# A change to a kernel

A Trainium2 kernel in raw Bass. Each change is traced through the code before it is run; then its result is given, and at the end why.

## The inputs

From the reference program:

~~~python
D_MODEL = 1024
BATCH = 1
SEQ = 256
DEPTH = 1
RET_HEADS = 8
RET_DK = 64
RET_DV = 128
RET_CHUNK = 128
ROPE_BASE = 10000.0
SB_HEADS = 8
SB_DH = 64
SB_BLOCK = 128
PEER_HEADS = 8
N_KEYS = 128
N_EXPERTS = N_KEYS * N_KEYS
PEER_TOPK = 16
PEER_DKEY = 256
PEER_CHUNK = 128
EPS = 1e-6
RET_QK = RET_HEADS * RET_DK
RET_V = RET_HEADS * RET_DV
SB_W = SB_HEADS * SB_DH
IN_SIZES = (RET_QK, RET_QK, RET_V, RET_V, SB_W, SB_W, SB_W, D_MODEL, D_MODEL)
IN_WIDTH = sum(IN_SIZES)
DEPTH_2 = 2
CHUNK = 64
N_MIXERS = 2
N_A_LAYERS = (DEPTH_2 + 1) // 2
N_B_LAYERS = DEPTH_2 // 2
SGU_CHUNK = 2 * CHUNK
SGU_HALF = D_MODEL
SGU_GROUPS = 16
SGU_GROUP_DIM = SGU_HALF // SGU_GROUPS
RWKV_HEAD_DIM = 64
RWKV_HEADS = D_MODEL // RWKV_HEAD_DIM
DECAY_LORA = 64
AAA_LORA = 64
GATE_LORA = 160
GN_EPS = 64e-5
N_SHIFT_MIX = 6
FFN_DIM = 2816
CONV_WIDTH = 3
RMS_EPS = 1e-6
_drawn_inputs = setup_inputs
def setup_inputs(seed=0):
    out = dict(first_inputs(seed))
    for name, value in second_inputs(seed + 1).items():
        if name != "x":
            out[name + "_2"] = value
    return out
def setup_inputs(seed=0):
    import zlib
    import numpy as np
    out = dict(_drawn_inputs(seed))
    spreads = {}
    factors = {'ret_k_norm': 2.995,
     'ret_group_norm': 2.78,
     'sb_q_norm': 3.978,
     'sb_k_norm': 4.257,
     'sgu_b_in_2': 3.666,
     'sgu_g_v_2': 5.213,
     'rwkv_w1_2': 8.0,
     'rwkv_w2_2': 8.0,
     'rwkv_a0_2': 3.331,
     'rwkv_a1_2': 8.0,
     'rwkv_a2_2': 8.0,
     'rwkv_k_k_2': 3.266,
     'rwkv_ln_w_2': 3.01,
     'rwkv_ln_b_2': 7.784,
     'ffn_conv_b_2': 3.216}
    for name, (base, spread) in spreads.items():
        noise = np.random.default_rng([zlib.crc32(name.encode()), seed]).standard_normal(out[name].shape)
        drawn = base * np.exp(spread * noise) if base else spread * noise
        out[name] = __import__('jax').numpy.asarray(drawn.astype(out[name].dtype))
    for name, factor in factors.items():
        out[name] = (out[name] * factor).astype(out[name].dtype)
    return out
~~~

## The kernel

This version passes the check below. Parts that the changes do not touch are left out, as marked.

~~~python
import numpy as np
import concourse.bass as bass
from concourse import mybir
P = 128
D = 1024
KT = D // P
SEQ = 256
TC = SEQ // P
HEADS = 8
DK = 64
DV = 128
N_KEYS = 128
TOPK = 16
SLOTS = HEADS * TOPK
F = 2816
FBLOCKS = F // 256
# ... lines 17 to 34 left out
CONST_AT = {}
# ... lines 36 to 50 left out
UNIT_W = 2048
RAW_SLOTS = 5
HI_SLOTS = 3
# ... lines 54 to 62 left out
SPLIT_UNITS = [n for n in range(N_UNITS) if n not in WHOLE_UNITS]
# ... lines 64 to 68 left out
SLOT_OF = [n % RAW_SLOTS if n < UNIT_AT["LORA1"] else (n - UNIT_AT["LORA1"]) % RAW_SLOTS for n in range(N_UNITS)]
# ... lines 70 to 76 left out
        self.at = {}
        self.next = 0
        self.held = set()
    def hold(self, names):
        self.held = {self.at[n][0] for n in names}
    def take(self, name, fills=1):
        while self.next in self.held:
            self.next = (self.next + 1) % 8
        b = self.next
        self.next = (b + 1) % 8
        self.fills[b] += fills
        self.at[name] = (b, self.uses[b], self.fills[b])
# ... lines 89 to 101 left out
def build(nc, d_x, d_const, d_param, d_rows, d_ring, d_k12, d_u, d_v, d_up, d_down, d_brow, d_final, d_out, upto=99):
    plan = BankPlan()
    sems = {}
    def S(name):
        if name not in sems:
            sems[name] = nc.alloc_semaphore(name)
        return sems[name]
    base = (nc.sbuf_base + 31) // 32 * 32
    total = (nc.sbuf_base + nc.sbuf_bytes_remaining - base) // 4
    def view(name, at, shape, dt=F32):
        return nc.alloc_sbuf_tensor_at(name, [P] + list(shape), dt, offset=base + 4 * at)
    at = 0
# ... lines 114 to 129 left out
    XT_AT = at - KT * SEQ
# ... lines 131 to 135 left out
    RING_AT = at
    SLOT_W = 2 * UNIT_W
# ... lines 138 to 142 left out
    ARENA_AT = RING_AT + (RAW_SLOTS + HI_SLOTS) * UNIT_W
# ... lines 144 to 146 left out
    DECAY_AT = CONST_AT["decay"][0]
# ... lines 148 to 150 left out
    def col(name, j, n=1):
        a = PARAM_AT[name] + j
        return param[:, a:a + n]
# ... lines 154 to 168 left out
    x_hi = view("x_hi", XT_AT, [KT, SEQ], F32R)
# ... lines 170 to 204 left out
    assert RING_AT + HALF_TILES * SEQ == ARENA_AT and a <= U_AT
# ... lines 206 to 211 left out
    x_lo = view("x_lo", DECAY_AT, [KT, SEQ], F32R)
# ... lines 213 to 221 left out
    a_hi = [view(f"a_hi{i}", XT_AT + SEQ * i, [SEQ], F32R) for i in range(2)]
    a_hi_f = [t[:, :].bitcast(F32) for t in a_hi]
    a_lo = [view(f"a_lo{i}", XT_AT + 512 + SEQ * i, [SEQ], F32R) for i in range(2)]
# ... lines 225 to 228 left out
    uT = view("uT", ARENA_AT, [KT, SEQ])
    vv = view("vv", ARENA_AT + 2048, [TC, D])
    y_lo = view("y_lo", ARENA_AT + 4096, [KT, SEQ], F32R)
    y_hi = view("y_hi", ARENA_AT + 6144, [KT, SEQ], F32R)
    x_lo_sgu = view("x_lo_sgu", ARENA_AT + 10240, [KT, SEQ], F32R)
    sq_junk = view("sq_junk", ARENA_AT + 6144, [TC, D])
    ws = view("ws", ARENA_AT + 8192, [16, P])
    acc = view("acc", ARENA_AT, [2, 4, SEQ])
    gate = view("gate", ARENA_AT + 2048, [2, 2, SEQ])
# ... lines 238 to 244 stand in the diff
    assert first_slots == [[2, 3], [0, 1]]
    up_tensors = lambda name, dt: [[[view(f"{name}{l}{i}{v}", raw_at[up_slots[l][2 * i + v]], [KT, 256], dt) for v in range(2)] for i in range(2)] for l in range(2)]
    up_raw, up_lo = up_tensors("up_raw", F32), up_tensors("up_lo", F32R)
    up_hi = [[view(f"up_hi{i}{v}", ARENA_AT + 8192 + SLOT_W * i + HALF_UP * v, [KT, 256], F32R) for v in range(2)] for i in range(2)]
# ... lines 249 to 255 left out
    def unit(name, n, shape=(KT, SEQ), dt=F32):
        return view(name, ARENA_AT + 2048 * n, list(shape), dt)
# ... lines 258 to 272 left out
    clT = view("clT", DECAY_AT, [KT, SEQ])
    starts = view("starts", BROW_AT, [KT * SEQ])
    decT = clT
    incT = view("incT", XT_AT, [KT, SEQ])
# ... lines 277 to 281 left out
    MX_AT, SG_AT = ARENA_AT + 2048, ARENA_AT + 2048 * 9
# ... lines 283 to 318 left out
    PS = [nc.alloc_psum_tensor(f"bank{b}", [P, 512], F32) for b in range(8)]
# ... lines 320 to 336 left out
    def drain(name, ins):
        ins.then_inc(drained[plan.at[name][0]], 1)
# ... lines 339 to 347 left out
    def wait_x(eng, i, c, j):
        if i == 0:
            eng.wait_ge(S(f"x{c}_loaded"), 16)
        elif i % 2:
            wait_drained(eng, ({1: "wo", 3: "so", 5: "wo2"}[i], j, c))
# ... lines 353 to 371 left out
    with nc.Block() as block:
        @block.tensor
        def _(pe):
# ... lines 375 to 380 left out
            def full(name, ins):
                ins.then_inc(filled[plan.at[name][0]], 1)
# ... lines 383 to 385 left out
            def parts(n, kt):
                h = SPLIT_UNITS.index(n)
                hi, lo = (w[:, :].rearrange("p (k n) -> p k n", k=kt) for w in (hi_tile(h), unit_lo[SLOT_OF[n]]))
                return hi, lo, lambda: pe.wait_ge(S("unit_hi_ready"), h + 1), lambda: pe.wait_ge(S("unit_lo_ready"), h + 1)
# ... lines 390 to 406 left out
            def rows_first(name, n, x_hi_, x_lo_, i, groups):
                outs = [fill((name, 0, c)) for c in range(TC)]
                at_ = lambda x, k, c: x[:, k, c * P:(c + 1) * P]
                for g, group in enumerate(groups):
                    units = [parts(n + half, 4) for half in group]
                    for c in range(TC):
                        if c and g == 0 and i:
                            transposes_of_tokens(i, c)
                        for half, (hi, _, wait_hi, _) in zip(group, units):
# ... lines 416 to 423 left out
                    for half, (_, lo, _, wait_lo) in zip(group, units):
# ... lines 425 to 436 left out
            def rows(name, n, j, x_hi_, x_lo_, halves=2, arrived=None, tokens_last=False):
                outs = [fill((name, j, c)) for c in range(TC)]
                for half in range(halves):
                    hi, lo, wait_hi, wait_lo = parts(n + half, 4)
# ... lines 441 to 472 left out
            def cols(name, n, b, x_hi_, x_lo_, arrived=None):
                hi, lo, wait_hi, wait_lo = parts(n, KT)
# ... lines 475 to 489 left out
            def first_cols(name, n, x_hi_, x_lo_, i):
# ... lines 491 to 493 left out
                part = lambda b, m: outs[b][:, m * SEQ:(m + 1) * SEQ]
# ... lines 495 to 636 left out
            for b in range(8):
                used = plan.uses[b]
                pe.wait_ge(drained[b], used)
            def hidden(t, q, first):
# ... lines 641 to 644 left out
                hi, lo = (w.rearrange("p (k e) -> p k e", k=KT) for w in (rows_hi[q % 2][:, :], rows_lo[q][:, :]))
# ... lines 646 to 714 left out
            plan.next = 0
            transposes_of_tokens(2, 0)
            rows_first("sv", UNIT_AT["SV"], x_hi, x_lo_sgu, 2, ([0, 1],))
            pe.wait_ge(S("experts_added"), 4)
            rows("sv", UNIT_AT["SV"] + 2, 1, x_hi, x_lo_sgu)
            for b in range(4):
                cols("su", UNIT_AT["SU"] + b, b, x_hi, x_lo_sgu)
# ... lines 722 to 736 left out
            for j in range(2):
                rows("so", UNIT_AT["SOUT"] + 2 * j, j, y_hi, y_lo, arrived=None if j else y_arrived, tokens_last=j == 1)
            if upto < 6:
                return
            def cols_by_parts(name, n, b, x_hi_, x_lo_, hi_arrived, lo_arrived):
                hi, lo, wait_hi, wait_lo = parts(n, KT)
# ... lines 743 to 746 left out
                for k in range(KT):
                    hi_arrived(k)
                    for m in range(2):
                        mm(out_(m), tile(hi, k, m), x_hi_[:, k, :], start=k == 0 and m == 0, stop=False, skip_group_check=True)
                wait_lo()
                for k in range(KT):
                    for m in range(2):
                        mm(out_(m), tile(lo, k, m), x_hi_[:, k, :], start=False, stop=False, skip_group_check=True)
                for k in range(KT):
                    lo_arrived(k)
                    for m in range(2):
                        t = mm(out_(m), tile(hi, k, m), x_lo_[:, k, :], start=False, stop=k == KT - 1, skip_group_check=True)
# ... lines 759 to 765 stand in the diff
                for b in set(range(8)) - turned:
                    pe.wait_ge(drained[b], plan.uses[b])
# ... lines 768 to 808 stand in the diff
                    parts = [(h_hi, down_hi, None), (h_lo, down_hi, "h_lo_ready"), (h_hi, down_lo, "down_lo_ready")]
                    if last:
                        parts = [parts[0], parts[2], parts[1]]
                    places = [(c, b) for c in range(TC) for b in range(2)]
                    for open_ in [[p] for p in places] if last else [places]:
                        for part, (h, w, ready) in enumerate(parts):
                            if part:
                                pe.wait_ge(S(ready), n + (base_ + 1))
                            for m in range(2):
                                for c, b in open_:
                                    t = mm(PS[4 + 2 * c + b][:, :], h[s][:, m, c * P:(c + 1) * P], w[s][:, m, b * 512:(b + 1) * 512],
# ... lines 820 to 833 stand in the diff
            if upto < 7:
                return
            plan.next = 0
            transposes_of_norm(4)
            plan.hold([("xt", 4, b) for b in range(4)])
# ... lines 839 to 868 left out
            for b in range(4):
# ... lines 870 to 873 left out
                if b == 0:
# ... lines 875 to 879 left out
                    plan.hold([])
# ... lines 881 to 1056 left out
            def turned(th):
                pe.wait_ge(S("ys_ready"), 2 * th + 2)
                for b in range(2):
                    o = fill(("yt", th, b), 2)
                    ends = [None, None]
                    for j in range(4):
                        for half in range(2):
                            for par in range(2):
                                r = head(par)
                                at_ = j * P + half * RCH
                                ends[par] = mm(o[r, at_:at_ + RCH], ys[r, 2 * th + half, 4 * b + j, :], ident[r, r], start=True, stop=True)
                    full_by_heads(("yt", th, b), ends)
            def out_rows(j, c):
                o = fill(("wo2", j, c))
                for half in range(2):
                    n = UNIT_AT["WO"] + 2 * j + half
                    hi, lo, wait_hi, wait_lo = parts(n, 4)
# ... lines 1074 to 1076 left out
                    for k in range(4):
                        mm(o[:, :], tokens(yg_hi, k), hi[:, k, :], start=half == 0 and k == 0, stop=False)
                    wait_drained(pe, ("yt", c, half))
                    for k in range(4):
                        mm(o[:, :], tokens(yg_lo, k), hi[:, k, :], start=False, stop=False)
                    wait_lo()
                    for k in range(4):
                        t = mm(o[:, :], tokens(yg_hi, k), lo[:, k, :], start=False, stop=half == 1 and k == 3)
                    if half:
                        full(("wo2", j, c), t)
                    elif c == TC - 1:
                        t.then_inc(S("first_half_done"), 1)
                        halves_done[0] += 1
                        release[n] = (S("first_half_done"), halves_done[0])
                if c == TC - 1:
# ... lines 1092 to 1099 stand in the diff
        @block.sync
        def _(sp):
            def load(n, free=False):
                if BEFORE[n] is not None and not free:
                    wait_released(sp, BEFORE[n])
# ... lines 1105 to 1135 left out
            if upto >= 4:
# ... lines 1137 to 1146 left out
                for n in range(RAW_SLOTS):
# ... lines 1148 to 1150 left out
                    if upto >= 5:
                        sp.wait_ge(S("rows_used"), HALF_TILES)
                        load(UNIT_AT["SV"] + n, free=True)
                    v_rounds(rounds[n], rounds[n + 1])
            if upto >= 5:
                sp.wait_ge(S("rows_used"), N_KEYS)
                sp.dma_start(b_v[:, :], d_brow[:, 0:1024]).then_inc(S("b_v_loaded"), 16)
                sp.dma_start(b_s[:, :, :], d_brow[:, 2048:3072].rearrange("p (m t) -> p m t", m=8)).then_inc(S("b_s_loaded"), 16)
                sp.dma_start(ln_w[:, :, :], d_brow[:, 1024:1536].rearrange("p (m v) -> p m v", m=8)).then_inc(S("ln_loaded"), 16)
                sp.dma_start(ln_b[:, :, :], d_brow[:, 1536:2048].rearrange("p (m v) -> p m v", m=8)).then_inc(S("ln_loaded"), 16)
                for n in range(UNIT_AT["SV"] + RAW_SLOTS, UNIT_AT["LORA1"]):
# ... lines 1162 to 1171 stand in the diff
                        sp.wait_ge(S("down_done"), free)
                    sp.dma_start(whole(down_raw[s]), d_down[l][n].rearrange("p (m n) -> p m n", m=2)).then_inc(S(f"down{s}_loaded"), 16)
                before = UNIT_AT["WO" if l else "SOUT"]
                if l == 0:
                    wait_released(sp, UNIT_AT["WS"])
                up(0, 0, None, 0)
                wait_released(sp, before)
                up(0, 0, None, 1)
                for j in range(2):
                    wait_filled(sp, ("wo2" if l else "so", j, 1))
# ... lines 1182 to 1192 stand in the diff
                feed_loads(0)
# ... lines 1194 to 1202 stand in the diff
                for c in range(TC):
                    for j in range(2):
                        wait_drained(sp, ("v", j, c))
                sp.wait_ge(S("kk_ready"), 1)
                for c in range(NRC):
# ... lines 1208 to 1234 left out
        def _(act):
            A = nc.scalar.activation
            step = Steps(act, S("act_steps"))
            def norm_sums(i, before_last=None):
# ... lines 1239 to 1242 left out
                for n, (c, j) in enumerate(order):
# ... lines 1244 to 1247 left out
                    A(XN[:, c, w], X[:, c, w], ACT.Square, scale=1.0 / 32, accum_out=norm_ss(i, c, j)).then_inc(S("norm_ss"), 1)
                    if j:
                        act.wait_ge(S("norm_ss"), 4 * i + n + 1)
                        act.wait_ge(S("norm_ms"), 2 * i + c + 1)
                        A(norm_sd(i, c), norm_ss(i, c, 1), ACT.Sqrt, bias=norm_ss(i, c, 0)).then_inc(S("norm_sd"), 1)
            def hi_of(name, dst, gain=None):
                o = wait_filled(act, name)
                for m in range(2):
                    scale = 1.0 if gain is None else col(gain[0], gain[1] + m)
                    t = A(dst[:, m, :], o[:, m * SEQ:(m + 1) * SEQ], ACT.Copy, scale=scale)
# ... lines 1258 to 1267 stand in the diff
                while made[0] <= last:
                    n = made[0]
                    made[0] += 1
                    if n in WHOLE_UNITS:
# ... lines 1272 to 1276 left out
                    A(hi_tile(h)[:, :], unit_raw[SLOT_OF[n]][:, :], ACT.Copy).then_inc(S("unit_hi_ready"), 1)
            def copy(name, dst):
                o = wait_filled(act, name)
                drain(name, A(dst, o[:, :], ACT.Copy))
# ... lines 1281 to 1286 left out
            for j in range(N_WIN):
# ... lines 1288 to 1304 left out
                if 8 <= j <= 11:
                    for h in (2 * j - 16, 2 * j - 15):
                        o = wait_filled(act, ("ry", h))
                        drain(("ry", h), A(Y[:, :, h * DV:(h + 1) * DV], o[:, 0:256].rearrange("p (c e) -> p c e", c=TC), ACT.Copy))
                if j == 10:
                    hi_of(("sb", 0), sb_hi[:, 0:2, :])
                if j in (8, 10):
                    act.wait_ge(S("minus_abs_ready"), (j - 6) // 2)
                    step(A(SP[:, :, :], SP[:, :, :], ACT.Exp))
                    A(SP[:, :, :], SP[:, :, :], ACT.Ln, bias=C("ones")[:, 0:1]).then_inc(S("ln_ready"), 1)
# ... lines 1315 to 1341 left out
            def hidden_gelu(t, q):
                act.wait_ge(S("hidden_filled"), t + 1)
                A(table[:, t, :], PS[q % 4][:, 0:SEQ], ACT.Gelu_apprx_tanh).then_inc(S("hidden_used"), 1)
            def hidden_gelu_in_bank(t, q):
                act.wait_ge(S("hidden_filled"), t + 1)
                A(PS[q % 4][:, 0:SEQ], PS[q % 4][:, 0:SEQ], ACT.Gelu_apprx_tanh).then_inc(S("gelu_ready"), 1)
            def hidden_round(i, first=False):
                for q in range(ROWS_RING):
# ... lines 1350 to 1354 left out
                    A(rows_hi[q % 2][:, :], rows_raw[q][:, :], ACT.Copy).then_inc(S("u_hi_ready"), 1)
# ... lines 1356 to 1365 left out
            def half_round(i, in_bank=ROWS_RING):
                for q in range(ROWS_RING):
# ... lines 1368 to 1370 left out
                    A(rows_hi[q % 2][:, :], rows_raw[q][:, :], ACT.Copy).then_inc(S("u_hi_ready"), 1)
# ... lines 1372 to 1379 left out
            def output_round(i, first=False):
                for q in range(ROWS_RING):
# ... lines 1382 to 1385 left out
                    A(rows_hi[q % 2][:, :], rows_raw[q][:, :], ACT.Copy).then_inc(S("v_hi_ready"), 1)
# ... lines 1387 to 1389 left out
                    A(a_hi[q % 2][:, :], table[:, t, :], ACT.Copy).then_inc(S("a_hi_ready"), 1)
# ... lines 1391 to 1413 left out
            for b in range(4):
                o = wait_filled(act, ("su", b))
                for m in range(2):
                    t = A(uT[:, 2 * b + m, :], o[:, m * SEQ:(m + 1) * SEQ], ACT.Gelu, bias=col("b_u", 2 * b + m))
                drain(("su", b), t)
            units_ahead(UNIT_AT["SOUT"])
            for b in range(4):
# ... lines 1421 to 1423 left out
                A(y_hi[:, 2 * b:2 * b + 2, :], PS[plan.at[("sp", b)][0]][:, :], ACT.Copy).then_inc(S("y_hi_ready"), 1)
# ... lines 1425 to 1428 left out
            def feed_forward(l):
                base_ = FBLOCKS * l
                at_ = PARAM_AT[f"conv{l}"]
                before = (16 * 6 * l, 16 * 5 * l)
                def hi_up(n, s, turn, half=None):
                    for v in range(2) if half is None else (half,):
                        act.wait_ge(S(f"up{s}{v}_loaded"), turn + (before[s] + 16))
                        A(whole(up_hi[s][v]), whole(up_raw[l][s][v]), ACT.Copy).then_inc(S(f"up_hi{v}_ready"), 1)
                def hi_down(n, s, turn):
# ... lines 1438 to 1451 stand in the diff
                hi_up(0, 0, 0, 0)
                norm_sums(3 + 2 * l, lambda: hi_up(0, 0, 0, 1))
                norm_split(3 + 2 * l, f"norm_ffn{l}")
                hi_up(1, 1, 0)
# ... lines 1456 to 1462 left out
                with act.Fori(1, FBLOCKS // 2 - 1) as i:
# ... lines 1464 to 1469 left out
                block_(FBLOCKS - 3, 0, False)
                hi_up(FBLOCKS - 1, 0, 16 * (FBLOCKS // 2))
                hi_down(FBLOCKS - 2, 1, 16 * (FBLOCKS // 2 - 1))
                block_(FBLOCKS - 2, 1, False)
                hi_down(FBLOCKS - 1, 0, 16 * (FBLOCKS // 2))
                block_(FBLOCKS - 1, 0, False)
# ... lines 1476 to 1478 left out
            act.wait_ge(S("down_done"), FBLOCKS - 1)
            units_ahead(UNIT_AT["K"])
            norm_sums(4)
            for b in range(4):
                o = wait_filled(act, ("xt", 4, b))
                A(XT[:, 2 * b:2 * b + 2, :], o[:, :].rearrange("p (m t) -> p m t", m=2), ACT.Copy).then_inc(S("xt_copied"), 1)
            def mix_hi_of(name):
                _, x, _ = mixes[MIX.index(name)]
                for k in range(KT):
                    act.wait_ge(S("mix_ready"), KT * MIX.index(name) + k + 1)
                    A(splits[name][0][:, k, :], x[:, k, :], ACT.Copy, scale=col("norm_mix1", k)).then_inc(S("mx_hi_ready"), 1)
# ... lines 1490 to 1493 left out
            drain(("lora1",), A(lora[64:128, 0, :], o[64:128, 0:SEQ], ACT.Copy))
# ... lines 1495 to 1544 left out
            A(incT[:, :, :], clT[:, :, :], ACT.Exp, scale=-DECAY_SCALE).then_inc(S("exp_ready"), 1)
            act.wait_ge(S("cl_before_ready"), 1)
            A(sgT[:, :, :], sgT[:, :, :], ACT.Exp, scale=DECAY_SCALE).then_inc(S("exp_ready"), 1)
            A(decT[:, :, :], clT[:, :, :], ACT.Exp, scale=DECAY_SCALE).then_inc(S("exp_ready"), 1)
# ... lines 1549 to 1579 left out
            def bonus_sums(c):
                o = wait_filled(act, ("bo", c))
                drain(("bo", c), A(bonus[:, c, :], o[:, 0:PAIRS], ACT.Copy))
# ... lines 1583 to 1614 left out
            def yg_hi_of(th):
                for b in range(2):
                    act.wait_ge(S("yg_ready"), 2 * th + b + 1)
                    o = PS[plan.at[("yt", th, b)][0]]
                    A(yg_hi[:, 4 * b:4 * b + 4, th * P:(th + 1) * P], o[:, :].rearrange("p (j t) -> p j t", j=4), ACT.Copy).then_inc(S("yg_hi_ready"), 1)
# ... lines 1620 to 1629 left out
        def _(ve):
# ... lines 1631 to 1664 left out
            def lo_of(name, dst, hi, gain=None):
                o = wait_filled(ve, name)
                ve.wait_ge(S("turned_hi"), hi_made[name])
                for m in range(2):
                    src = o[:, m * SEQ:(m + 1) * SEQ]
                    hi_m = hi[:, m, :].bitcast(F32)
                    if gain is None:
                        t = V.tensor_tensor(dst[:, m, :], src, hi_m, ALU.subtract)
                    else:
# ... lines 1674 to 1684 stand in the diff
                drain(name, V.tensor_copy(dst, o[:, :]))
            def add_rows(name):
                def add(c, j):
                    o = wait_filled(ve, (name, j, c))
                    x = X[:, c, j * 512:(j + 1) * 512]
# ... lines 1690 to 1699 left out
            def head_norm(s):
# ... lines 1701 to 1718 left out
                part = [tmp[:, n // 2, (n % 2) * 512:(n % 2 + 1) * 512].rearrange("p (c h f) -> p c h f", c=TC, h=HEADS) for n in range(4)]
                x1, x2 = x[:, :, :, 0:half], x[:, :, :, half:DK]
                wave = lambda t: bc(t.unsqueeze(2), [TC, HEADS, half])
                for dst, src, t in ((part[0], x1, cos), (part[1], x2, sin), (part[2], x1, sin), (part[3], x2, cos)):
                    step.mark(V.tensor_tensor(dst, src, wave(t), ALU.mult))
                step.sync()
                step.mark(V.tensor_tensor(x1, part[0], part[1], ALU.subtract))
                V.tensor_tensor(x2, part[2], part[3], ALU.add).then_inc(S("qk_ready"), 1)
# ... lines 1727 to 1754 left out
            def stick_weights(half):
                for h in range(4):
                    o = wait_filled(ve, ("cum", 4 * half + h))
                    drain(("cum", 4 * half + h), V.tensor_tensor(Z[:, h, :], Z[:, h, :], o[:, 0:384], ALU.subtract))
# ... lines 1759 to 1840 left out
            for c in range(TC):
# ... lines 1842 to 1860 left out
                V.tensor_tensor(g4, best[:, c, :, :], bc(best[:, c, :, 0:1], [HEADS, TOPK]), ALU.subtract).then_inc(S("margin_ready"), 1)
# ... lines 1862 to 1898 left out
            def hidden_into_table(t, q, groups):
# ... lines 1900 to 1902 left out
                V.tensor_tensor(h, PS[q % 4][:, 0:SEQ], h, ALU.mult).then_inc(S("hidden_used"), 1)
            def gates_into_table(n, q, first=False, last=False):
# ... lines 1905 to 1909 left out
                V.tensor_tensor(h, PS[6 + q % 2][:, :].rearrange("p (q n) -> p n q", q=4), h, ALU.mult).then_inc(S("gates_applied"), 1)
# ... lines 1911 to 1926 left out
            with ve.Fori(0, N_KEYS // ROWS_RING) as i:
                for q in range(ROWS_RING):
                    ve.wait_ge(S("v_hi_ready"), i * ROWS_RING + (q + 1))
                    V.tensor_tensor(rows_lo[q][:, :], rows_raw[q][:, :], rows_hi_f[q % 2], ALU.subtract).then_inc(S("v_lo_ready"), 1)
            def add_open_banks(sem, turn, ready, count):
                def add(c, h):
# ... lines 1933 to 1935 left out
                    V.tensor_tensor(x, PS[4 + 2 * c + h][:, :], x, ALU.add).then_inc(S(sem), 1)
# ... lines 1937 to 1958 left out
            def y_lo_of(b):
                ve.wait_ge(S("y_hi_ready"), b + 1)
                drain(("sp", b), V.tensor_tensor(y_lo[:, 2 * b:2 * b + 2, :], PS[plan.at[("sp", b)][0]][:, :],
                                                 y_hi[:, 2 * b:2 * b + 2, :].bitcast(F32), ALU.subtract))
            for b in range(4):
                o = wait_filled(ve, ("sp", b))
                for m in range(2):
                    n = 2 * b + m
                    y = o[:, m * SEQ:(m + 1) * SEQ].rearrange("p (c t) -> p c t", c=TC)
                    step.mark(V.scalar_tensor_tensor(y, y, col("g_v", n), bc(b_s[:, n, :].unsqueeze(1), [TC, P]), ALU.mult, ALU.add))
# ... lines 1969 to 1977 left out
            def feed_forward(l):
                base_ = FBLOCKS * l
                at_ = PARAM_AT[f"conv{l}"]
                def lo_up(n, s):
# ... lines 1982 to 1999 stand in the diff
                    V.tensor_tensor(whole(h_raw[s]), gate[:, s, :, :], acc[:, s, 2:4, :], ALU.mult).then_inc(S("h_raw_ready"), 1)
                    ve.wait_ge(S("h_hi_ready"), n + (base_ + 1))
                    V.tensor_tensor(whole(h_lo[s]), whole(h_raw[s]), as_f32(h_hi[s]), ALU.subtract).then_inc(S("h_lo_ready"), 1)
                norm_rows(3 + 2 * l, add_rows("wo2" if l else "so"))
                norm_split(3 + 2 * l, f"norm_ffn{l}", xf_lo)
# ... lines 2005 to 2010 left out
                with ve.Fori(1, FBLOCKS // 2 - 1) as i:
# ... lines 2012 to 2015 left out
                block_(FBLOCKS - 3, 0, False)
                lo_up(FBLOCKS - 1, 0)
                block_(FBLOCKS - 2, 1, False)
                block_(FBLOCKS - 1, 0, False)
                return add_open_banks("ffn_added", l + 1, "down_done", base_ + FBLOCKS)
# ... lines 2021 to 2025 left out
            for b in range(4):
# ... lines 2027 to 2030 left out
                V.tensor_tensor(XX[:, two, 1:SEQ], o[:, :, 0:SEQ - 1], XT[:, two, 1:SEQ], ALU.subtract).then_inc(S("xx_ready"), 1)
                V.tensor_scalar(XX[:, two, 0:1], XT[:, two, 0:1], -1.0, None, ALU.mult).then_inc(S("xx_ready"), 1)
            ve.wait_ge(S("xx_ready"), 8)
            def mixed(name):
                _, x, mu = mixes[MIX.index(name)]
                for k in range(KT):
                    t = V.scalar_tensor_tensor(x[:, k, :], XX[:, k, :], col("mu", 8 * mu + k), turned[k], ALU.mult, ALU.add)
                    t.then_inc(S("mix_ready"), 1)
            def mix_lo_of(name):
                hi, lo = splits[name]
                _, x, _ = mixes[MIX.index(name)]
                for k in range(KT):
                    ve.wait_ge(S("mx_hi_ready"), KT * SPLIT.index(name) + k + 1)
                    V.scalar_tensor_tensor(lo[:, k, :], x[:, k, :], col("norm_mix1", k), hi[:, k, :].bitcast(F32), ALU.mult, ALU.subtract).then_inc(S("mx_lo_ready"), 1)
            mixed("K")
            mix_lo_of("K")
            V.tensor_scalar(one_less_ka, col("k_a", 0, KT), -1.0, 1.0, ALU.mult, ALU.add).then_inc(S("one_less_ka_ready"), 1)
# ... lines 2048 to 2062 left out
            V.tensor_tensor(sgT[:, :, :], clT[:, :, :], sgT[:, :, :], ALU.subtract).then_inc(S("cl_before_ready"), 1)
# ... lines 2064 to 2184 left out
            def yg_of(th):
                for b in range(2):
                    o = wait_filled(ve, ("yt", th, b))[:, :].rearrange("p (j t) -> p j t", j=4)
                    V.tensor_tensor(o, o, gT[:, 4 * b:4 * b + 4, th * P:(th + 1) * P], ALU.mult).then_inc(S("yg_ready"), 1)
            def yg_lo_of(th):
                for b in range(2):
                    ve.wait_ge(S("yg_hi_ready"), 2 * th + b + 1)
                    w = (slice(None), slice(4 * b, 4 * b + 4), slice(th * P, (th + 1) * P))
                    o = PS[plan.at[("yt", th, b)][0]][:, :].rearrange("p (j t) -> p j t", j=4)
                    drain(("yt", th, b), V.tensor_tensor(yg_lo[w], o, yg_hi[w].bitcast(F32), ALU.subtract))
# ... lines 2195 to 2201 left out
            drain(("y_", c), V.tensor_tensor(ys[:, c, :, :], o, bc(each(64, c).unsqueeze(2), [PAIRS, DK]), ALU.subtract))
# ... lines 2203 to 2215 left out
        def _(g):
# ... lines 2217 to 2229 left out
            def unit_lo_piece(n, i, pieces):
                w = slice(i * UNIT_W // pieces, (i + 1) * UNIT_W // pieces)
                hi = hi_tile(SPLIT_UNITS.index(n))[:, w].bitcast(F32)
# ... lines 2233 to 2241 left out
            with g.Fori(0, N_KEYS // ROWS_RING) as i:
                for q in range(ROWS_RING):
                    g.wait_ge(S("u_hi_ready"), i * ROWS_RING + (q + 1))
                    nc.gpsimd.tensor_tensor(rows_lo[q][:, :], rows_raw[q][:, :], rows_hi_f[q % 2], ALU.subtract).then_inc(S("u_lo_ready"), 1)
            if upto < 4:
                return
            def activations_lo(i, q):
                g.wait_ge(S("a_hi_ready"), i * ROWS_RING + (q + 1))
                nc.gpsimd.tensor_tensor(a_lo[q % 2][:, :], table[:, i * ROWS_RING + q, :], a_hi_f[q % 2], ALU.subtract).then_inc(S("a_lo_ready"), 1)
# ... lines 2251 to 2268 left out
            def feed_forward(l):
                base_ = FBLOCKS * l
                def lo_up(n, s):
                    g.wait_ge(S("up_hi1_ready"), n + (base_ + 1))
                    nc.gpsimd.tensor_tensor(whole(up_lo[l][s][1]), whole(up_raw[l][s][1]), as_f32(up_hi[s][1]), ALU.subtract).then_inc(S("up_lo1_ready"), 1)
                def lo_down(n, s):
                    g.wait_ge(S("down_hi_ready"), n + (base_ + 1))
                    nc.gpsimd.tensor_tensor(whole(down_lo[s]), whole(down_raw[s]), as_f32(down_hi[s]), ALU.subtract).then_inc(S("down_lo_ready"), 1)
# ... lines 2277 to 2293 left out
            gain = col("norm_mix1", 0, KT)
# ... lines 2295 to 2300 left out
            TT(lora1[:, 0, :, :, :], lora1[:, 0, :, :, :], bc(gain.unsqueeze(2).unsqueeze(3), [KT, 2, DK]), ALU.mult).then_inc(S("lora1_scaled"), 1)
# ... lines 2302 to 2343 left out
def _constants():
    out = np.zeros((P, CONST_W), np.float32)
    def put(name, a):
        at, w = CONST_AT[name]
# ... lines 2348 to 2372 left out
def _layout(inputs):
# ... lines 2374 to 2384 left out
    for unit, n, at in ((lora1, "rwkv_w1_2", 0), (lora1, "rwkv_a1_2", 512), (gate1, "rwkv_g1_2", 0)):
# ... lines 2386 to 2412 left out
    up = f["ffn_w_up_2"].reshape(2, KT, P, 2, FBLOCKS, 256).transpose(0, 4, 2, 3, 1, 5).reshape(2, FBLOCKS, P, 4 * D)
# ... lines 2414 to 2437 left out
~~~

## The check

Each version is built for the chip and then run in the instruction-level simulator with its race detector on. The run must end, and the outputs must be finite and agree with the reference within bounds. A version can fail by a data race, a semaphore race, a deadlock, NaN or inf, wrong values, a read of memory that it has not written, or a refusal by the build. The simulator fills memory that was never written with NaN and refuses most reads of bytes that still belong to an earlier tile.

## Change 1, to the kernel above

~~~diff
--- before.py
+++ after.py
@@ -238,7 +238,9 @@
     h_raw = [view(f"h_raw{i}", ARENA_AT + 3072 + 512 * i, [2, SEQ]) for i in range(2)]
     h_lo = [view(f"h_lo{i}", ARENA_AT + 3072 + 512 * i, [2, SEQ], F32R) for i in range(2)]
     h_hi = [view(f"h_hi{i}", ARENA_AT + 4096 + 512 * i, [2, SEQ], F32R) for i in range(2)]
-    xf_lo = view("xf_lo", ARENA_AT + 6144, [KT, SEQ], F32R)
+    x_lo_hi = view("x_lo_hi", DECAY_AT, [2, XT_AT - DECAY_AT], F32R)
+    xf_lo, xf_hi = (x_lo_hi[:, n, 0:KT * SEQ].rearrange("p (k t) -> p k t", k=KT) for n in range(2))
+    x_both = lambda k: x_lo_hi[:, :, k * SEQ:(k + 1) * SEQ]
     HALF_UP = 2048
     first_slots = [[(SLOT_OF[UNIT_AT[n]] + 4) % RAW_SLOTS, SLOT_OF[UNIT_AT[n]]] for n in ("SOUT", "WO")]
     up_slots = [f + [n for n in range(4) if n not in f] for f in first_slots]
@@ -759,7 +761,7 @@
                 full((name, b), t)
                 release_when_filled(n, (name, b))
             def feed_forward(l):
-                plan.held = {0, 1} | {plan.at[("wo2" if l else "so", 1, c)][0] for c in range(TC)}
+                plan.held = {0, 1, 2, 3} | {plan.at[("wo2" if l else "so", 1, c)][0] for c in range(TC)}
                 transposes_of_norm(3 + 2 * l)
                 plan.held = set()
                 turned = {plan.at[("xt", 3 + 2 * l, b)][0] for b in range(4)}
@@ -768,41 +770,39 @@
                 base_ = FBLOCKS * l
                 def first_up(n, s):
                     tile = lambda w, v, m, k: w[s][v][:, k, m * P:(m + 1) * P]
-                    part = lambda v, m: PS[2 * s + v][:, m * SEQ:(m + 1) * SEQ]
                     both = [(v, m) for v in range(2) for m in range(2)]
                     for v in range(2):
                         pe.wait_ge(S(f"up_hi{v}_ready"), n + (base_ + 1))
                     for k in range(KT):
                         wait_x_hi(pe, 3 + 2 * l, k // 2)
                         for v, m in both:
-                            mm(part(v, m), tile(up_hi, v, m, k), x_hi[:, k, :], start=k == 0 and m == 0, stop=False, skip_group_check=True)
+                            mm(PS[2 * v + m][:, SEQ:], tile(up_hi, v, m, k), xf_hi[:, k, :], start=k == 0, stop=False, skip_group_check=True)
                     for k in range(KT):
                         wait_x_lo(pe, 3 + 2 * l, k // 2)
                         for v, m in both:
-                            mm(part(v, m), tile(up_hi, v, m, k), xf_lo[:, k, :], start=False, stop=False, skip_group_check=True)
+                            mm(PS[2 * v + m][:, 0:SEQ], tile(up_hi, v, m, k), xf_lo[:, k, :], start=False, stop=False, skip_group_check=True)
                     for v in range(2):
                         pe.wait_ge(S(f"up_lo{v}_ready"), n + (base_ + 1))
                         for m in range(2):
                             for k in range(KT):
-                                t = mm(part(v, m), tile(up_lo[l], v, m, k), x_hi[:, k, :], start=False, stop=k == KT - 1, skip_group_check=True)
-                    t.then_inc(S("up_filled"), 1)
-                def up(n, s, reuse):
-                    if reuse is not None:
-                        pe.wait_ge(S("up_used"), reuse)
+                                t = mm(PS[2 * v + m][:, SEQ:], tile(up_lo[l], v, m, k), xf_hi[:, k, :], start=False, stop=k == KT - 1, skip_group_check=True)
+                            t.then_inc(S("up_filled"), 1)
+                def up(n, s, before):
                     for v in range(2):
                         pe.wait_ge(S(f"up_hi{v}_ready"), n + (base_ + 1))
                         for m in range(2):
-                            o = PS[2 * s + v][:, m * SEQ:(m + 1) * SEQ]
+                            j = 2 * v + m
+                            o = PS[j]
+                            pe.wait_ge(S("up_used"), before * 4 + (4 * base_ + j + 1))
                             tile = lambda w, k: w[s][v][:, k, m * P:(m + 1) * P]
                             lo = up_lo[l]
                             for k in range(KT):
-                                mm(o, tile(up_hi, k), x_hi[:, k, :], start=k == 0, stop=False)
-                                mm(o, tile(up_hi, k), xf_lo[:, k, :], start=False, stop=False)
+                                mm(o[:, :], tile(up_hi, k), x_both(k), start=k == 0, stop=False, skip_group_check=True)
                             if m == 0:
                                 pe.wait_ge(S(f"up_lo{v}_ready"), n + (base_ + 1))
                             for k in range(KT):
-                                t = mm(o, tile(lo, k), x_hi[:, k, :], start=False, stop=k == KT - 1)
-                    t.then_inc(S("up_filled"), 1)
+                                t = mm(o[:, SEQ:], tile(lo, k), xf_hi[:, k, :], start=False, stop=k == KT - 1, skip_group_check=True)
+                            t.then_inc(S("up_filled"), 1)
                 def down(n, s, first=False, last=False):
                     pe.wait_ge(S("h_hi_ready"), n + (base_ + 1))
                     pe.wait_ge(S("down_hi_ready"), n + (base_ + 1))
@@ -820,14 +820,14 @@
                                            start=first and part == 0 and m == 0, stop=last and part == 2 and m == 1, skip_group_check=True)
                         t.then_inc(S("down_done" if places[-1] in open_ else "first_rows_summed"), 1)
                 first_up(0, 0)
-                up(1, 1, None)
+                up(1, 1, 0)
                 down(0, 0, first=True)
-                up(2, 0, base_ + 1)
+                up(2, 0, 1)
                 down(1, 1)
                 with pe.Fori(1, FBLOCKS // 2) as i:
-                    up(i * 2 + 1, 1, i * 2 + base_)
+                    up(i * 2 + 1, 1, i * 2)
                     down(i * 2, 0)
-                    up(i * 2 + 2, 0, i * 2 + (base_ + 1))
+                    up(i * 2 + 2, 0, i * 2 + 1)
                     down(i * 2 + 1, 1)
                 down(FBLOCKS - 1, 0, last=True)
             feed_forward(0)
@@ -1092,8 +1092,10 @@
                     release_when_filled(n, ("wo2", j, c))
             for th in range(2):
                 turned(th)
+                plan.next = 2 * th
                 for j in range(2):
                     out_rows(j, th)
+                plan.next = 5
             if upto < 8:
                 return
             feed_forward(1)
@@ -1162,10 +1164,10 @@
                     load(n)
             def feed_loads(l):
                 base_ = FBLOCKS * l
-                def up(n, s, free, half=None):
-                    if free is not None:
-                        sp.wait_ge(S("up_filled"), free)
+                def up(n, s, used, half=None):
                     for v in range(2) if half is None else (half,):
+                        if used is not None:
+                            sp.wait_ge(S("up_filled"), used * 4 + (4 * base_ + 2 * v + 2))
                         sp.dma_start(whole(up_raw[l][s][v]), d_up[l][n][:, v * HALF_UP:(v + 1) * HALF_UP].rearrange("p (k n) -> p k n", k=KT)).then_inc(S(f"up{s}{v}_loaded"), 16)
                 def down(n, s, free):
                     if free is not None:
@@ -1182,11 +1184,11 @@
                 up(1, 1, None)
                 down(0, 0, None)
                 down(1, 1, None)
-                up(2, 0, base_ + 1)
+                up(2, 0, 0)
                 with sp.Fori(1, FBLOCKS // 2) as i:
-                    up(i * 2 + 1, 1, i * 2 + base_)
+                    up(i * 2 + 1, 1, i * 2 - 1)
                     down(i * 2, 0, i * 2 + (base_ - 1))
-                    up(i * 2 + 2, 0, i * 2 + (base_ + 1))
+                    up(i * 2 + 2, 0, i * 2)
                     down(i * 2 + 1, 1, i * 2 + base_)
                 down(FBLOCKS - 1, 0, base_ + FBLOCKS - 2)
             if upto >= 6:
@@ -1194,9 +1196,9 @@
             if upto >= 7:
                 for n in range(UNIT_AT["LORA1"], UNIT_AT["WO"]):
                     if n == UNIT_AT["LORA1"]:
-                        sp.wait_ge(S("up_filled"), FBLOCKS - 1)
+                        sp.wait_ge(S("up_filled"), 4 * FBLOCKS - 4)
                     elif n == UNIT_AT["LORA1"] + 2:
-                        sp.wait_ge(S("up_filled"), FBLOCKS)
+                        sp.wait_ge(S("up_filled"), 4 * FBLOCKS)
                     elif n == UNIT_AT["LORA1"] + 4:
                         sp.wait_ge(S("down_done"), FBLOCKS)
                     load(n, free=n < UNIT_AT["LORA1"] + RAW_SLOTS)
@@ -1258,10 +1260,11 @@
                 t.then_inc(S("turned_hi"), 1)
                 hi_made[name] = len(hi_made) + 1
             def norm_split(i, gain, banks=range(4)):
+                hi = xf_hi if i in (3, 5) else x_hi
                 for b in banks:
                     o = wait_filled(act, ("xt", i, b))
                     for k, w, part in turned_parts(i, b, o):
-                        t = A(x_hi[:, k, w], part, ACT.Copy, scale=col(gain, k))
+                        t = A(hi[:, k, w], part, ACT.Copy, scale=col(gain, k))
                     t.then_inc(S("x_hi_ready"), 1)
             made = [0]
             def units_ahead(last):
@@ -1438,14 +1441,15 @@
                     act.wait_ge(S(f"down{s}_loaded"), turn + (before[s] + 16))
                     A(whole(down_hi[s]), whole(down_raw[s]), ACT.Copy).then_inc(S("down_hi_ready"), 1)
                 def block_(n, s, first):
-                    act.wait_ge(S("up_filled"), n + (base_ + 1))
                     if not first:
                         act.wait_ge(S("h_raw_ready"), n + (base_ - 1))
                     for j in range(4):
-                        z = PS[2 * s + j // 2][:, (j % 2) * SEQ:(j % 2 + 1) * SEQ]
+                        act.wait_ge(S("up_filled"), n * 4 + (4 * base_ + j + 1))
+                        A(acc[:, s, j, :], PS[j][:, 0:SEQ], ACT.Copy).then_inc(S("tap2_ready"), 1)
+                        act.wait_ge(S("z_added"), n * 4 + (4 * base_ + j + 1))
                         tap = lambda k: param[:, bass.ds(n * 16 + (at_ + 4 * j + k), 1)]
-                        A(acc[:, s, j, :], z, ACT.Identity, scale=tap(2), bias=tap(3)).then_inc(S("tap2_ready"), 1)
-                    act.wait_ge(S("gate_conv"), n + (base_ + 1))
+                        A(acc[:, s, j, :], PS[j][:, SEQ:], ACT.Identity, scale=tap(2), bias=tap(3)).then_inc(S("tap2_ready"), 1)
+                    act.wait_ge(S("up_used"), n * 4 + (4 * base_ + 2))
                     A(gate[:, s, :, :], acc[:, s, 0:2, :], ACT.Silu).then_inc(S("silu_ready"), 1)
                     act.wait_ge(S("h_raw_ready"), n + (base_ + 1))
                     A(whole(h_hi[s]), whole(h_raw[s]), ACT.Copy).then_inc(S("h_hi_ready"), 1)
@@ -1674,11 +1678,12 @@
                         t = V.scalar_tensor_tensor(dst[:, m, :], src, col(gain[0], gain[1] + m), hi_m, ALU.mult, ALU.subtract)
                 drain(name, t)
             def norm_split(i, gain, x_lo_):
+                hi = xf_hi if i in (3, 5) else x_hi
                 for b in range(4):
                     o = wait_filled(ve, ("xt", i, b))
                     wait_x_hi(ve, i, b)
                     for k, w, part in turned_parts(i, b, o):
-                        t = V.scalar_tensor_tensor(x_lo_[:, k, w], part, col(gain, k), x_hi[:, k, w].bitcast(F32), ALU.mult, ALU.subtract)
+                        t = V.scalar_tensor_tensor(x_lo_[:, k, w], part, col(gain, k), hi[:, k, w].bitcast(F32), ALU.mult, ALU.subtract)
                     drain(("xt", i, b), t)
             def copy(name, dst):
                 o = wait_filled(ve, name)
@@ -1982,18 +1987,16 @@
                     ve.wait_ge(S("up_hi0_ready"), n + (base_ + 1))
                     V.tensor_tensor(whole(up_lo[l][s][0]), whole(up_raw[l][s][0]), as_f32(up_hi[s][0]), ALU.subtract).then_inc(S("up_lo0_ready"), 1)
                 def block_(n, s, first):
-                    ve.wait_ge(S("tap2_ready"), n * 4 + 4 * (base_ + 1))
-                    z = [PS[2 * s + j // 2][:, (j % 2) * SEQ:(j % 2 + 1) * SEQ] for j in range(4)]
                     tap = lambda j, k: param[:, bass.ds(n * 16 + (at_ + 4 * j + k), 1)]
                     for j in range(4):
-                        V.scalar_tensor_tensor(acc[:, s, j, 1:SEQ], z[j][:, 0:SEQ - 1], tap(j, 1), acc[:, s, j, 1:SEQ], ALU.mult, ALU.add).then_inc(S("tap1_ready"), 1)
-                    ve.wait_ge(S("tap1_ready"), n * 4 + 4 * (base_ + 1))
-                    for j in range(4):
-                        t = V.scalar_tensor_tensor(acc[:, s, j, 2:SEQ], z[j][:, 0:SEQ - 2], tap(j, 0), acc[:, s, j, 2:SEQ], ALU.mult, ALU.add)
-                        if j == 1:
-                            t.then_inc(S("gate_conv"), 1)
-                    t.then_inc(S("up_used"), 1)
-                    ve.wait_ge(S("up_used"), n + (base_ + 1))
+                        z = PS[j][:, SEQ:]
+                        ve.wait_ge(S("tap2_ready"), n * 8 + (8 * base_ + 2 * j + 1))
+                        V.tensor_tensor(z, z, acc[:, s, j, :], ALU.add).then_inc(S("z_added"), 1)
+                        ve.wait_ge(S("tap2_ready"), n * 8 + (8 * base_ + 2 * j + 2))
+                        V.scalar_tensor_tensor(acc[:, s, j, 1:SEQ], z[:, 0:SEQ - 1], tap(j, 1), acc[:, s, j, 1:SEQ], ALU.mult, ALU.add).then_inc(S("tap1_ready"), 1)
+                        ve.wait_ge(S("tap1_ready"), n * 4 + (4 * base_ + j + 1))
+                        V.scalar_tensor_tensor(acc[:, s, j, 2:SEQ], z[:, 0:SEQ - 2], tap(j, 0), acc[:, s, j, 2:SEQ], ALU.mult, ALU.add).then_inc(S("up_used"), 1)
+                    ve.wait_ge(S("up_used"), n * 4 + 4 * (base_ + 1))
                     ve.wait_ge(S("silu_ready"), n + (base_ + 1))
                     if not first:
                         ve.wait_ge(S("down_done"), n + (base_ - 1))
~~~

### Trace

1. The hunks, in order.
- Views: `xf_lo` leaves ARENA+6144. A new tensor `x_lo_hi` at DECAY_AT, shape [2, XT_AT−DECAY_AT], holds `xf_lo` (row 0) and `xf_hi` (row 1); `x_both(k)` is [128, 2, 256].
- PE `feed_forward`: `plan.held` grows from {0,1} to {0,1,2,3}, plus two wo2/so banks.
- `first_up`, `up`: one whole bank PS[j], j=2v+m, per output; columns 0:256 take hi·lo, columns 256:512 take hi·hi and lo·hi. `up_filled` counts 4 per block; a wait on `up_used` per bank.
- Call sites: the third argument becomes the previous block's number.
- RWKV tail: `plan.next = 2*th` before `out_rows`, `plan.next = 5` after.
- SP: `up_filled` waits rescaled.
- ACT and DVE `norm_split`: norms 3 and 5 use `xf_hi`.
- ACT `block_`: two activations per j, new `z_added`, `gate_conv` replaced by `up_used`.
- DVE `block_`: a new add into PSUM, waits per j.

2. Layout. `xf_hi` starts at DECAY_AT + (XT_AT−DECAY_AT) = XT_AT, the bytes of `x_hi`. `xf_lo` is DECAY_AT..+2048, the bytes of `x_lo`. Rows do not overlap if XT_AT−DECAY_AT ≥ 2048; `x_lo` and `x_hi`, both 2048 wide, sit at these two offsets. No new space. The gap's value is in left-out lines; the Trainium skill (SBUF) gives refusal at a step of 32768 elements, and a constants-to-XT gap of that size would exceed half a 57344-word partition. The output `o[:, :]` is 512 fp32, one bank, matching 2×256 moving elements.

3. Who writes under the new names? ACT `A(hi[:, k, w], ...)` for i in (3,5) and DVE `norm_split(3 + 2 * l, ..., xf_lo)` write all 8 k. PE waits `wait_x_hi`, `wait_x_lo` in `first_up` before reading; later `up` calls follow on PE. Only the 0:2048 columns of each row are read, so the gap is never touched. Could `xf_lo` overwrite live data at DECAY_AT? For l=0 the SGU layer uses `x_lo_sgu` in the arena. For l=1 `clT`/`decT` alias it; their readers belong to the recurrence that feeds `ys`, `yt`, `wo2`, then the rows of norm 5, which DVE waits for through `wait_filled(("xt", 5, b))`. After l=0, `clT` is written only after norm 4, behind `down_done` = 11, after PE's last `up`. The printed chain orders both.

4. Bank allocation, l=1. th=0: `turned(0)` takes two yt banks, then next=0: (wo2,0,0)→0, (wo2,1,0)→1; next=5. th=1: yt→5,6; next=2: (wo2,0,1)→2, (wo2,1,1)→3; next=5. Held = {0,1,2,3} ∪ {1,3}; the four xt banks become 5,6,7,4, none in 0..3. Could yt(0,·) land on 0 or 1, so that `fill(("wo2",0,0))` waits on a drain needing itself? The yt drain comes from `yg_lo_of`, which depends on `full_by_heads` and ACT's `yg_hi_of`, not on wo2; the starting `plan.next` is left out. For l=0: next=0, SGU takes lead to `so` banks computed in left-out lines. If (so,1,c) fell outside 0..3, six banks would be held and four xt takes would share two. The `su` takes 4 after 4 `sv` and some xt, then 4 `sp`, then 4 `so`: with 4 xt that is 16 takes before `so`, giving (so,0,·)=0,1 and (so,1,·)=2,3, held = {0,1,2,3}, xt = 4..7. The old `{0, 1} |` form fits that count. Before `first_up`, `for b in set(range(8)) - turned: pe.wait_ge(drained[b], ...)` frees banks 0..3.

5. Written-bits. The Trainium skill (PSUM): `first_mm` clears the whole bank's bits on the quadrants that the matmul writes, and a later matmul without `first_mm` overwrites where they are clear. `first_up`: k=0 `start=True` on PS[j][:, 256:], once per bank; the first lo matmul on 0:256 finds clear bits and overwrites, k=1..7 add; the third pass adds onto 256:. `up`: k=0 writes all 512 columns with start; the lo pass adds on 256:. Sum of halves = hi·lo + hi·hi + lo·hi, as before. DVE's write into z is overwritten by the next `start`.

6. Counts, l=0, bank j. PE raises `up_filled` to 4n+j+1 on the last matmul of bank j; ACT waits `n*4+j+1`: 1..4, then 5..8, last block 41..44. ACT copy raises `tap2_ready` to 8n+2j+1, DVE adds, `z_added` = 4n+j+1, ACT Identity raises 8n+2j+2, DVE taps, `tap1_ready`, `up_used` = 4n+j+1. For l=1, base_=11: offsets 44 and 88, equal to the totals after layer 0. `up(1,1,0)` waits `up_used` 1..4; loop i=1: `up(3,1,2)` waits 9..12, block 2; i=4: `up(10,0,9)` waits 37..40. Each is block n−1's last read of that bank.

7. Bank conflicts. PS[j] is touched in the chain PE → ACT copy → DVE add → ACT Identity → DVE taps → PE, each link a semaphore on the producing instruction. ACT on PS[j+1] runs beside DVE on PS[j]: different banks. ACT's Identity overwrites `acc[:, s, j]` after `z_added`, DVE's read of it. The first copy into `acc` at block n: its earlier readers, Silu and the `h_raw` product of block n−2, lie behind `h_raw_ready ≥ n+base_−1`. Silu waits `up_used ≥ 4n+2`, the tap-0 of j=1; j=0 is the first increment. `tensor_tensor(z, z, acc)` has one PSUM input, in place, fp32: legal.

8. Cycle? ACT order: `block_(8)`, `hi_up(10)`, `hi_down(9)`, `block_(9)`, `hi_down(10)`, `block_(10)`. `hi_up(10)` needs SP's load, waiting `up_filled ≥ 8*4+2v+2` = 34, 36, given by `up(8)`. PE `up(10)` needs `up_used` of block 9, which needs `up(9)`, earlier on PE. `down(8)` needs `h_hi_ready` 9 from `block_(8)`. `up(9)` needs block 8's taps; DVE block 8 comes after block 7, whose tail waits `down_done` for block 5. At the start ACT runs `hi_up(1)` before block 0, whose `up_filled` waits need only `first_up`. Lines 1456–1469 are left out. No printed cycle.

9. SP reuse. `up(2,0,0)`: v=0 waits 2, v=1 waits 4, the last PE reads of `up_lo[0][v]`, which alias the raw tile. Loop i=1: `up(3,1,1)` waits 6, 8; `up(4,0,2)` waits 10, 12. LORA1: 40 means block 9 done, 44 block 10, the old 10 and 11 rescaled. ACT's rewrite of `up_hi[s][v]` follows that load, hence PE's reads of half v.

10. Semaphore races. Each of `up_filled`, `tap2_ready`, `z_added`, `tap1_ready`, `up_used` has one incrementing engine; the Trainium skill (TensorE) has matmuls complete in program order. `gate_conv` loses both its increment and its wait.

11. Weighing. No printed line gives a fault. The riskiest new accesses are PE's `start` on PS[j] while DVE reads z, closed by `pe.wait_ge(S("up_used"), before * 4 + ...)`, and `xf_lo` over DECAY_AT, closed by the xt fill wait. Residual risk lies in left-out bank counts and other DECAY_AT users. The version is expected to pass.

Verdict before the run: it passes the check (chance of passing: 77 in 100).

### Result

The version passed the check. It also gave the right result on a Trainium2 chip.

## Why change 1 passed

A near version read memory that it had not written, or went out of bounds:

~~~text
RuntimeError: Attempt to read data for sbuf tensor x_lo_hi_143 (id: 100) accessed memory that's potentially conflicting with
  - x_hi_77 (line 112, 
~~~

From that version to this one (the hunks that bear on the fault; 3 others are left out):

~~~diff
--- before.py
+++ after.py
@@ -239,6 +239,6 @@
     h_lo = [view(f"h_lo{i}", ARENA_AT + 3072 + 512 * i, [2, SEQ], F32R) for i in range(2)]
     h_hi = [view(f"h_hi{i}", ARENA_AT + 4096 + 512 * i, [2, SEQ], F32R) for i in range(2)]
-    xf_lo = view("xf_lo", DECAY_AT, [KT, SEQ], F32R)
     x_lo_hi = view("x_lo_hi", DECAY_AT, [2, XT_AT - DECAY_AT], F32R)
+    xf_lo, xf_hi = (x_lo_hi[:, n, 0:KT * SEQ].rearrange("p (k t) -> p k t", k=KT) for n in range(2))
     x_both = lambda k: x_lo_hi[:, :, k * SEQ:(k + 1) * SEQ]
     HALF_UP = 2048
@@ -1261,8 +1261,9 @@
                 hi_made[name] = len(hi_made) + 1
             def norm_split(i, gain, banks=range(4)):
+                hi = xf_hi if i in (3, 5) else x_hi
                 for b in banks:
                     o = wait_filled(act, ("xt", i, b))
                     for k, w, part in turned_parts(i, b, o):
-                        t = A(x_hi[:, k, w], part, ACT.Copy, scale=col(gain, k))
+                        t = A(hi[:, k, w], part, ACT.Copy, scale=col(gain, k))
                     t.then_inc(S("x_hi_ready"), 1)
             made = [0]
@@ -1678,9 +1679,10 @@
                 drain(name, t)
             def norm_split(i, gain, x_lo_):
+                hi = xf_hi if i in (3, 5) else x_hi
                 for b in range(4):
                     o = wait_filled(ve, ("xt", i, b))
                     wait_x_hi(ve, i, b)
                     for k, w, part in turned_parts(i, b, o):
-                        t = V.scalar_tensor_tensor(x_lo_[:, k, w], part, col(gain, k), x_hi[:, k, w].bitcast(F32), ALU.mult, ALU.subtract)
+                        t = V.scalar_tensor_tensor(x_lo_[:, k, w], part, col(gain, k), hi[:, k, w].bitcast(F32), ALU.mult, ALU.subtract)
                     drain(("xt", i, b), t)
             def copy(name, dst):
~~~

The easiest place to break was the merged moving operand in `up`: `mm(o[:, :], tile(up_hi, k), x_both(k), ...)` reads both halves through one tensor, `x_lo_hi`, whose row 1 starts at DECAY_AT + (XT_AT − DECAY_AT) = XT_AT, the bytes of `x_hi`. The deciding rule comes from the check and the message: most reads are refused while the bytes still belong to another tensor, even at the same address.

The near version kept `xf_lo` as its own view and let ACT write `x_hi[:, k, w]`. Nothing wrote under the name `x_lo_hi`, and the message names that pair: a read of `x_lo_hi_143` conflicting with `x_hi_77`. The reader is likely the first `x_both(0)` matmul in `up(1, 1, 0)`, if `first_up` there still read `x_hi` and `xf_lo` under their own names; its lines in that version are not printed.

Two of the lines that keep this version right follow. `xf_lo, xf_hi = (x_lo_hi[:, n, 0:KT * SEQ]...` makes both halves slices of the tensor that PE reads. `hi = xf_hi if i in (3, 5) else x_hi` in ACT's `norm_split` makes the hi writes go through it, and DVE writes `xf_lo`. `wait_x_hi` and `wait_x_lo` order those writes before PE's reads. The printed hunks change no address and no wait, so its bytes on a chip would likely be right (not run).

The trace in hindsight. The forecast was right. Step 3 decided it: it asked who writes under the new names and found ACT's `A(hi[:, k, w], ...)` and DVE's `xf_lo`. Step 11 ranked other accesses as riskier than this naming.

Steps 2, 3, 4 and 8 rested in part on left-out lines, and step 4's count of 16 takes was a guess. The pass settles the gap size, the bank plan and the DECAY_AT reuse.

To carry over. When a change adds one wide tensor over bytes that older views already name, so that a single matmul can read both, check that every producer now writes through slices of the new tensor. An equal address under the old name does not satisfy the simulator's ownership check.
